# A change to a kernel

A Trainium2 kernel in Tile. Each change is traced through the code before it is run; then its result is given, and at the end why.

## The inputs

From the reference program:

~~~python
D_MODEL = 1024
BATCH = 1
SEQ = 1024
DEPTH = 1
DEC_BATCH = 1
DEC_SEQ = 64
PAST_LEN = 128
CHUNK = 64
PLE_DIM = 256
W_A = D_MODEL
N_BLOCKS_A = 16
BLOCK_A = W_A // N_BLOCKS_A
CONV_W = 4
LRU_C = 8.0
N_HEADS_B = 16
HEAD_DIM = 64
W_B = N_HEADS_B * HEAD_DIM
Q_BLOCK = 128
N_BRANCH = 2
D_IN_TOTAL = 2 * W_A + 4 * W_B + N_HEADS_B + N_BRANCH * D_MODEL
EPS = 1e-6
kernel_name = "hawk_fox_parallel_stream_step"
_drawn_inputs = setup_inputs
def setup_inputs(seed: int = 0) -> dict:
    key = jax.random.key(seed)
    ks = jax.random.split(key, 32)
    f32 = jnp.float32
    nrm = lambda k, shape, s=1.0: (jax.random.normal(k, shape, f32) * s)
    u_a = jax.random.uniform(ks[20], (DEPTH, W_A), f32, minval=0.9, maxval=0.999)
    a0 = u_a ** (1.0 / LRU_C)
    return {
        "x_prompt": nrm(ks[0], (BATCH, SEQ, D_MODEL)),
        "x_sample": nrm(ks[1], (DEC_BATCH, DEC_SEQ, D_MODEL)),
        "p_prompt": nrm(ks[2], (DEPTH, BATCH, SEQ, PLE_DIM)),
        "p_sample": nrm(ks[3], (DEPTH, DEC_BATCH, DEC_SEQ, PLE_DIM)),
        "cache_k": nrm(ks[4], (DEPTH, DEC_BATCH, PAST_LEN, N_HEADS_B, HEAD_DIM)),
        "cache_v": nrm(ks[5], (DEPTH, DEC_BATCH, PAST_LEN, N_HEADS_B, HEAD_DIM)),
        "cache_logf": jax.nn.log_sigmoid(3.0 + nrm(ks[6], (DEPTH, DEC_BATCH, PAST_LEN, N_HEADS_B))),
        "state_h": nrm(ks[7], (DEPTH, DEC_BATCH, W_A), 0.5),
        "state_conv": nrm(ks[8], (DEPTH, DEC_BATCH, CONV_W - 1, W_A)),
        "w_in": nrm(ks[9], (DEPTH, D_MODEL, D_IN_TOTAL), D_MODEL ** -0.5),
        "conv_w": nrm(ks[10], (DEPTH, CONV_W, W_A), 0.5),
        "conv_b": nrm(ks[11], (DEPTH, W_A), 0.01),
        "w_rg_a": nrm(ks[12], (DEPTH, N_BLOCKS_A, BLOCK_A, BLOCK_A), BLOCK_A ** -0.5),
        "b_rg_a": nrm(ks[13], (DEPTH, W_A), 0.01),
        "w_rg_x": nrm(ks[14], (DEPTH, N_BLOCKS_A, BLOCK_A, BLOCK_A), BLOCK_A ** -0.5),
        "b_rg_x": nrm(ks[15], (DEPTH, W_A), 0.01),
        "a_param": jnp.log(a0) - jnp.log1p(-a0),
        "b_f": 3.0 + nrm(ks[16], (DEPTH, N_HEADS_B), 0.5),
        "w_branch": nrm(ks[17], (DEPTH, N_BRANCH, W_A, D_MODEL), W_A ** -0.5),
        "w_o": nrm(ks[18], (DEPTH, D_MODEL, D_MODEL), D_MODEL ** -0.5),
        "g_pre": 1.0 + nrm(ks[19], (DEPTH, D_MODEL), 0.01),
        "g_post": 1.0 + nrm(ks[21], (DEPTH, D_MODEL), 0.01),
        "w_ple_gate": nrm(ks[22], (DEPTH, D_MODEL, D_MODEL), D_MODEL ** -0.5),
        "w_ple_proj": nrm(ks[23], (DEPTH, PLE_DIM, D_MODEL), PLE_DIM ** -0.5),
        "g_ple": 1.0 + nrm(ks[24], (DEPTH, D_MODEL), 0.01),
    }
def setup_inputs(seed=0):
    import zlib
    import numpy as np
    out = dict(_drawn_inputs(seed))
    spreads = {}
    factors = {'cache_logf': 14.419,
     'b_rg_a': 46.096,
     'b_rg_x': 42.548,
     'g_pre': 5.664,
     'g_post': 42.057,
     'g_ple': 64.0,
     'state_conv': 2.946,
     'conv_b': 5.969}
    for name, (base, spread) in spreads.items():
        noise = np.random.default_rng([zlib.crc32(name.encode()), seed]).standard_normal(out[name].shape)
        drawn = base * np.exp(spread * noise) if base else spread * noise
        out[name] = __import__('jax').numpy.asarray(drawn.astype(out[name].dtype))
    for name, factor in factors.items():
        out[name] = (out[name] * factor).astype(out[name].dtype)
    return out
~~~

## The kernel

This version passes the check below. Parts that the changes do not touch are left out, as marked.

~~~python
from collections import deque
import concourse.bass as bass
import concourse.tile as tile
from concourse import mybir
F32 = mybir.dt.float32
F32R = mybir.dt.float32r
AF = mybir.ActivationFunctionType
ALU = mybir.AluOpType
AX = mybir.AxisListType
P = 128
D = 1024
KT = D // P
SEQ = 1024
DEC = 64
T = SEQ + DEC
NBLK = SEQ // P
PAST = 128
NH = 16
HD = 64
NP = NH // 2
PLE = 256
EPS = 1e-6
NEG = -1e30
C_XA, C_GA, C_Q, C_K, C_V, C_GB, C_FL, C_MA, C_MB = (
    0, 1024, 2048, 3072, 4096, 5120, 6144, 6160, 7184)
CH = [(0, 364), (364, 364), (728, 360)]
VCH = [(0, 346), (346, 346), (692, 348)]
W_SC = 1092
GC = 364
LAT_S0, LAT_S1, LAT_T, LAT_V = 2500.0, 3200.0, 2500.0, 1500.0
AHEAD = 4000
WAKE = 32
GA_EARLY = (1, 3, 5)
LN1P = [1.0 / 15, 1.0 / 13, 1.0 / 11, 1.0 / 9, 1.0 / 7, 1.0 / 5, 1.0 / 3]
class Pool:
    def __init__(self, tc, **kw):
        self.guard = tc.tile_pool(**kw)
        self.pool = self.guard.__enter__()
    def tile(self, *a, **kw):
        return self.pool.tile(*a, **kw)
    def close(self):
        self.guard.__exit__(None, None, None)
def hybrid_step(tc, a, o):
    nc = tc.nc
    PSUM = bass.MemoryType.PSUM
    act, dve, pool, pe, sp = nc.scalar, nc.vector, nc.gpsimd, nc.tensor, nc.sync
    def sb(name, bufs=1, side=None):
        kw = {"side": side} if side else {}
        return Pool(tc, name=name, bufs=bufs, reuse_waits="tile", **kw)
    def ps(name, bufs=1):
        return Pool(tc, name=name, bufs=bufs, space=PSUM, reuse_waits="tile")
    def f(ap):
        return ap.bitcast(F32)
    def copy_act(out, in_, scale=1.0):
        act.activation(out=out, in_=in_, func=AF.Copy, scale=scale)
    def sub(eng, out, in0, in1):
        eng.tensor_tensor(out=out, in0=in0, in1=in1, op=ALU.subtract)
    dram = Pool(tc, name="dram", bufs=1, space=bass.MemoryType.DRAM)
    d_rows = dram.tile([NH, 6, SEQ], F32, name="d_rows")
    d_cs = dram.tile([2, NH, PAST + DEC], F32, name="d_cs")
    d_ma = dram.tile([KT, P, T], F32, name="d_ma")
    d_mb = dram.tile([KT, P, T], F32, name="d_mb")
    d_y = dram.tile([NP, P, T], F32, name="d_y")
    d_gb = dram.tile([KT, P, T], F32, name="d_gb")
    d_ga = dram.tile([KT, P, T], F32, name="d_ga")
    d_mix = dram.tile([KT, P, T], F32, name="d_mix")
    cst = sb("cst")
    warm = cst.tile([P, 1], F32, name="warm")
    dve.memset(warm[:, :], 1.0)
    act.activation(out=warm[:, :], in_=warm[:, :], func=AF.Sqrt)
    ident = cst.tile([P, P], F32, name="ident")
# ... lines 72 to 74 left out
    mask = cst.tile([P, P], F32, name="mask")
# ... lines 76 to 78 left out
    mask_s = cst.tile([P, PAST + DEC], F32, name="mask_s")
# ... lines 80 to 84 left out
    head_of = cst.tile([2, P], F32, name="head_of")
# ... lines 86 to 90 left out
    ones = cst.tile([P, PAST + DEC], F32, name="ones")
    pool.memset(ones[:, :], 1.0)
    vt = cst.tile([P, 96], F32, name="vt")
    sp4 = cst.tile([P, KT], F32, name="sp4")
    nsp8 = cst.tile([P, KT], F32, name="nsp8")
    fin = cst.tile([P, 8, KT], F32, name="fin")
    small = sb("small", bufs=2)
    def tiny(n, name, w=1, tag=None):
        return small.tile([P, w], F32, name=name, tag=tag or name)[:n, :]
    def rstd_of(ss, out, scale, tmp=None):
        n = ss.shape[0]
        v, y, t = tmp or [tiny(n, f"r_{c}") for c in "vyt"]
        dve.tensor_scalar(out=v, in0=ss, scalar1=scale, scalar2=EPS, op0=ALU.mult, op1=ALU.add)
        act.activation(out=y, in_=v, func=AF.Sqrt)
        dve.reciprocal(out=y, in_=y)
        dve.tensor_tensor(out=t, in0=y, in1=y, op=ALU.mult)
        dve.tensor_tensor(out=t, in0=t, in1=v, op=ALU.mult)
        dve.tensor_scalar(out=t, in0=t, scalar1=-0.5, scalar2=1.5, op0=ALU.mult, op1=ALU.add)
        dve.tensor_tensor(out=out, in0=y, in1=t, op=ALU.mult)
    def half_log1p_exp_neg_abs(pl, x, w, name):
        e, s, q = (pl.tile([P, w], F32, name=f"{name}_{k}")[:, :] for k in "esq")
# ... lines 112 to 122 left out
    def three(out, ah, al, bh, bl, start, stop):
        pe.matmul(out, ah, bh, start=start, stop=False)
        pe.matmul(out, ah, bl, start=False, stop=False)
        pe.matmul(out, al, bh, start=False, stop=stop)
    def passes(out, pairs):
        for i, ((ah, al), (bh, bl)) in enumerate(pairs):
            three(out, ah, al, bh, bl, i == 0, i == len(pairs) - 1)
    def passes_half(out, pairs):
        n = len(pairs)
        for i, (xhl, (bh, bl)) in enumerate(pairs):
            if i == 0:
                pe.matmul(out, xhl, bh, start=True, stop=False)
            pe.matmul(out[:DEC, :], xhl[:, :DEC], bl, start=False, stop=False)
            if i > 0:
                pe.matmul(out, xhl, bh, start=False, stop=(i == n - 1))
    def panel_steps(pl, wh, wl, xs, evac, chunks=CH):
        for c, (t0, n) in enumerate(chunks):
            acc = pl.tile([P, 512], F32, name="acc", tag="acc")
            for k in range(KT):
                three(acc[:, :n], wh[:, k, :], wl[:, k, :], xs[k][0][:, t0:t0 + n], xs[k][1][:, t0:t0 + n],
                      k == 0, k == KT - 1)
                if k == KT - 1:
                    evac(c, t0, n, acc[:, :n])
                yield
    def run(steps):
        for _ in steps:
            pass
# ... lines 150 to 153 left out
    wpool = sb("wpool", bufs=2)
# ... lines 155 to 167 left out
    def choose():
        if qk_left and may_project[0](qk_left[0]) and len(gates) <= n_gates - 2:
            p = qk_left.popleft()
            ks, qs_ = (w_in[:, c + p * P:c + (p + 1) * P] for c in (C_K, C_Q))
            return [(ks, ("k", p)), (qs_, ("q", p))]
        if gates:
            src, dst = gates.popleft()
            return [(src, ("r", dst))]
        if not qk_left and later:
            return [later.popleft()]
        return []
    def fetch(src, tag):
        raw = wpool.tile([P, KT, P], F32, name="wraw")
        tc.keep_in_program_order(sp.dma_start(raw[:, :, :], src.rearrange("(k p) n -> p k n", p=P)))
        ahead.append([tag, raw, None])
    chosen = deque()
    def look_ahead():
        while len(ahead) < 2:
            if not chosen:
                chosen.extend(choose())
            if not chosen:
                return
            fetch(*chosen.popleft())
    def split_next(eng):
        if ahead and ahead[0][2] is None:
            raw = ahead[0][1]
            wh = wpool.tile([P, KT, P], F32R, name="wh")
            wl = wpool.tile([P, KT, P], F32R, name="wl")
            copy_act(wh[:, :, :], raw[:, :, :])
            sub(eng, wl[:, :, :], raw[:, :, :], f(wh[:, :, :]))
            ahead[0][2] = (wh, wl)
    def panel(eng=None):
        look_ahead()
        if not ahead:
            return None
        split_next(eng or dve)
        tag, _, w = ahead.popleft()
        look_ahead()
        split_next(eng or dve)
        return tag, w
    def spill(dst, t0, n, z):
        s = wpool.tile([P, GC], F32, name="st")
        copy_act(s[:, :n], z)
        act.dma_start(dst[:, t0:t0 + n], s[:, :n])
    mm = ps("mm", bufs=2)
    xpool = sb("xpool")
    XH = [xpool.tile([P, 4, T], F32R, name=f"xh{g}") for g in range(2)]
    XL = [xpool.tile([P, 4, T], F32R, name=f"xl{g}") for g in range(2)]
    xs = [(XH[k // 4][:, k % 4, :], XL[k // 4][:, k % 4, :]) for k in range(KT)]
# ... lines 217 to 220 left out
    fl = flp.tile([P, NBLK + 1, NH], F32, name="fl")
    lp = flp.tile([P, NH], F32, name="lp")
    g_pre = p1.tile([P, D], F32, name="g_pre")
    bf = p1.tile([P, NH], F32, name="bf")
    x_src = [(a["x_prompt"][b * P:(b + 1) * P, :], P, b * P) for b in range(NBLK)]
    x_src.append((a["x_sample"], DEC, SEQ))
    wvh = p1.tile([P, KT, 1040], F32R, name="wvh")
    wvl = p1.tile([P, KT, 1040], F32R, name="wvl")
    wf_raw = p1.tile([P, KT, NH], F32, name="wf_raw")
    xsl = p1.tile([P, KT, P], F32R, name="xsl")
    x_in = []
    x_nm = {}
    def load_x(b):
        src, n, _ = x_src[b]
        t = p1.tile([P, D], F32, name="x_in", tag="x_in", bufs=2)
        sp.dma_start(t[:n, :], src)
        x_in.append(t)
    raws = {}
    def load_wv(k):
        if k in (3, 4):
            raw = wpool.tile([P, KT, P], F32, name="wraw").rearrange("p k n -> p (k n)")
        else:
            raw = p1.tile([P, D], F32, name="wv_raw", tag="wv_raw", bufs=3)
        sp.dma_start(raw[:, :], w_in[k * P:(k + 1) * P, C_V:C_V + D])
        raws[k] = raw
    def split_wv(k):
        raw = raws.pop(k)
        copy_act(wvh[:, k, :D], raw[:, :])
        c = VCH[-1][0] if k else 0
        if k:
            sub(dve, wvl[:, k, :c], raw[:, :c], f(wvh[:, k, :c]))
        sub(pool, wvl[:, k, c:D], raw[:, c:], f(wvh[:, k, c:D]))
    def square_x(b):
        _, n, t0 = x_src[b]
        x = x_in[b]
        xn = p1.tile([P, D], F32, name="xn", tag="xn", bufs=1)
        ss = tiny(n, "ss")
        act.activation(out=xn[:n, :], in_=x[:n, :], func=AF.Square, accum_out=ss)
        x_nm[b] = xn, ss
    def rstd_x(b):
        r = tiny(x_src[b][1], "r_r")
        rstd_of(x_nm[b][1], r, 1.0 / D)
        x_nm[b] = x_nm[b][0], r
    def scale_x(b):
        _, n, _ = x_src[b]
        x = x_in[b]
        xn, r = x_nm[b]
        for c in (slice(0, D // 2), slice(D // 2, D)):
            dve.scalar_tensor_tensor(out=xn[:n, c], in0=x[:n, c], scalar=r, in1=g_pre[:n, c],
                                     op0=ALU.mult, op1=ALU.mult)
        x_nm[b] = xn
    def norm_x(b):
        square_x(b)
        rstd_x(b)
        scale_x(b)
    def turn_x(b):
        _, n, t0 = x_src[b]
        xn = x_nm.pop(b)
        for g in range(2):
            tp = p1t.tile([P, 4, P], F32, name="tp", tag="tp")
# ... lines 281 to 298 left out
    wake = p1t.tile([P, 512], F32, name="wake", tag="tp")
    for _ in range(WAKE):
# ... lines 301 to 320 left out
    vec = p1.tile([96, P], F32, name="vec")
    at = 0
# ... lines 323 to 326 left out
    V_CW, V_CB, V_BA, V_BX, V_AP, V_H0, V_HIST = 0, 32, 40, 48, 56, 64, 72
    pool.memset(fl[:, NBLK, :], 0.0)
    def weights(k, c):
        c0, w = VCH[c]
        return wvh[:, k, c0:c0 + w], wvl[:, k, c0:c0 + w]
    def evac_v(b, c, acc):
        _, n, t0 = x_src[b]
# ... lines 334 to 336 left out
        v_sb = p1.tile([P, VCH[-1][1]], F32, name="v_sb", tag="v_sb", bufs=2)
        copy_act(v_sb[:n, :wv], acc[:n, :wv])
        if b == NBLK:
            lo = p1.tile([DEC, VCH[-1][1]], F32, name="v_lo", tag="v_lo", bufs=1)
# ... lines 341 to 347 left out
    pair = [[p1v.tile([P, 512], F32, name="vacc", tag="vacc") for _ in VCH]]
    pair.append([p1v.tile([P, 512], F32, name="vacc", tag="vacc"),
                 mm.tile([P, 512], F32, name="acc", tag="acc"), mm.tile([P, 512], F32, name="acc", tag="acc")])
    def rows(b, ks):
        for k in ks:
            xh, xl = (t[:, b * P:(b + 1) * P] for t in xs[k])
            for p in range(3):
                for c, (_, w) in enumerate(VCH):
                    wh, wl = weights(k, c)
                    pe.matmul(pair[b][c][:, :w], xl if p == 2 else xh, wl if p == 1 else wh,
                              start=(k == 0 and p == 0), stop=(k == KT - 1 and p == 2))
# ... lines 359 to 374 left out
    for b in range(2, NBLK + 1):
        _, n, t0 = x_src[b]
# ... lines 377 to 380 left out
        for c, (_, w) in enumerate(VCH):
            acc = p1v.tile([P, 512], F32, name="vacc", tag="vacc")
# ... lines 383 to 390 left out
        if b == 2:
            vt_p = p1t.tile([P, 4, P], F32, name="vt_p", tag="tp")
# ... lines 393 to 399 left out
    tri = p1b.tile([P, P], F32, name="tri")
# ... lines 401 to 405 left out
    hl = half_log1p_exp_neg_abs(p1b, fl2, nfl, "ls")
    lf = p1b.tile([P, NBLK + 1, NH], F32, name="lf")
# ... lines 408 to 412 left out
    def gate_panel():
        (_, dst), w = panel()
        run(panel_steps(mm, *w, xs, lambda c, t0, n, z: spill(dst, t0, n, z)))
    gate_panel()
    nb = NBLK * NH
    cum_p = p1t.tile([P, 512], F32, name="cum_p", tag="tp")
    pe.matmul(cum_p[:, :nb], tri[:, :], lf2[:, :nb], start=True, stop=True)
    tot_p = p1v.tile([P, 512], F32, name="tot_p", tag="vacc")
    pe.matmul(tot_p[:, :nb], ones[:, :P], lf2[:, :nb], start=True, stop=True)
    cs_p = p1v.tile([P, 512], F32, name="cs_p", tag="vacc")
    pe.matmul(cs_p[:, :NH], tri[:, :], lp[:, :], start=True, stop=True)
    cs_p2 = p1v.tile([P, 512], F32, name="cs_p2", tag="vacc")
    pe.matmul(cs_p2[:DEC, :NH], ones[:, :DEC], lp[:, :], start=True, stop=False)
    pe.matmul(cs_p2[:DEC, :NH], tri[:DEC, :DEC], lf[:DEC, NBLK, :], start=False, stop=True)
    off = p1b.tile([P, NBLK, NH], F32, name="off")
# ... lines 428 to 430 left out
    cum = p1b.tile([P, NBLK, NH], F32, name="cum")
    cum2 = cum.rearrange("p b h -> p (b h)")
    dve.tensor_tensor(out=cum2, in0=cum_p[:, :nb], in1=off.rearrange("p b h -> p (b h)"), op=ALU.add)
    cs = p1b.tile([P, 2, NH], F32, name="cs")
# ... lines 435 to 437 left out
    for half in range(2):
        ct = p1t.tile([P, 512], F32, name="ct", tag="tp")
        for j in range(4):
            pe.transpose(ct[:NH, j * P:(j + 1) * P], cum[:, half * 4 + j, :], ident[:, :])
        cr = p1b.tile([NH, 6, 512], F32R, name="cr", tag="cr", bufs=2)
# ... lines 443 to 449 left out
    cs_t = p1v.tile([P, 512], F32, name="cs_t", tag="vacc")
    pe.transpose(cs_t[:NH, :PAST], cs[:, 0, :], ident[:, :])
    pe.transpose(cs_t[:NH, PAST:PAST + DEC], cs[:DEC, 1, :], ident[:DEC, :DEC])
    cs_r = p1b.tile([NH, 2, PAST + DEC], F32, name="cs_r")
# ... lines 454 to 458 left out
    neg = p1b.tile([P, KT], F32, name="neg")
# ... lines 460 to 471 left out
    qs = p2.tile([P, P], F32, name="qs")
    pool.memset(qs[:, :], 0.0)
    diag = [tuple(p2.tile([P, 512], F32R, name=f"diag{i}{s}") for s in "hl") for i in range(2)]
# ... lines 475 to 481 left out
    def spent(ns):
        now[0] += ns
    def project_k(p):
        for j in range(2):
            h = 2 * p + j
            t = {n: p2.tile([P, SEQ], F32R, name=n, tag=n, bufs=3) for n in ("q1", "q2", "k1", "k2")}
# ... lines 488 to 490 left out
        k_t[p] = p2.tile([P, T], F32, name="k_t", tag="k_t", bufs=1)
        def evac(c, t0, n, z):
            m = min(n, SEQ - t0)
            copy_act(k_t[p][:, t0:t0 + n], z)
            for j in range(2):
                t, zj = heads[2 * p + j], z[j * HD:(j + 1) * HD, :m]
                copy_act(t["k1"][:HD, t0:t0 + m], zj)
                sub(dve, t["k2"][:HD, t0:t0 + m], zj, f(t["k1"][:HD, t0:t0 + m]))
            if c == len(CH) - 1:
                for j in range(2):
                    t = heads[2 * p + j]
                    sp.dma_start(f(t["k1"][HD:, :]), f(t["k1"][:HD, :]))
        return evac
    def project_q(p):
        def evac(c, t0, n, z):
            m = min(n, SEQ - t0)
            for j in range(2):
                t, zj = heads[2 * p + j], z[j * HD:(j + 1) * HD, :m]
                copy_act(t["q1"][:HD, t0:t0 + m], zj, HD ** -0.5)
                dve.scalar_tensor_tensor(out=t["q1"][HD:, t0:t0 + m], in0=zj, scalar=HD ** -0.5,
                                         in1=f(t["q1"][:HD, t0:t0 + m]), op0=ALU.mult, op1=ALU.subtract)
            if m < n:
                for j in range(2):
                    js = slice(j * HD, (j + 1) * HD)
                    copy_act(qs[js, js], z[js, m:n], HD ** -0.5)
            if c == len(CH) - 1:
                for j in range(2):
                    t = heads[2 * p + j]
                    sp.dma_start(f(t["q2"][:HD, :]), f(t["q1"][:HD, :]))
                qk_at[p] = now[0] + 5000.0
# ... lines 521 to 541 left out
    def load_v(p):
        raw = p2.tile([P, NBLK, P], F32, name="v_raw", tag="v_raw", bufs=1)
        sp.dma_start(raw[:, :, :], o["v_prompt"][:, p * P:(p + 1) * P].rearrange("(b q) d -> q b d", q=P))
        for j in range(2):
            vv = p2.tile([P, NBLK, 2, HD], F32R, name="vv", tag="vv", bufs=3)
            src = raw[:, :, j * HD:(j + 1) * HD]
            pool.tensor_copy(vv[:, :, 0, :], src)
            sub(pool, vv[:, :, 1, :], src, f(vv[:, :, 0, :]))
            heads_v[2 * p + j] = vv
    heads_v = {}
    smp = {}
    def load_sample(p):
        cols = slice(p * P, (p + 1) * P)
        L = PAST + DEC
        t = {n: p2.tile(s, F32, name=n, tag=n, bufs=1) for n, s in
             (("kc", [P, P]), ("vc", [P, P]), ("vn", [DEC, P]), ("ckr", [2, L]), ("cqr", [1, P]))}
        sp.dma_start(t["kc"][:, :], a["cache_k"][:, cols])
        sp.dma_start(t["vc"][:, :], a["cache_v"][:, cols])
        sp.dma_start(t["vn"][:, :], o["v_sample"][:, cols])
        sp.dma_start(t["ckr"][:, :], d_cs[1, 2 * p:2 * p + 2, :])
        sp.dma_start(t["cqr"].rearrange("o (h t) -> o h t", h=2), d_cs[0:1, 2 * p:2 * p + 2, PAST:])
        smp[p] = t
    def scores(h, q2, par, pr):
# ... lines 565 to 569 left out
        s = p2s.tile([P, 1024 if big else 512], F32, name="s2" if big else "s1", tag="s2" if big else "s1")
# ... lines 571 to 596 left out
    def turn(u, g, q2, pr):
        tp = p2t.tile([P, 512], F32, name="tp2", tag="tp2")
# ... lines 599 to 604 left out
        else:
            th = p2.tile([P, 512], F32R, name="th", tag="th", bufs=2)
            tl = p2.tile([P, 512], F32R, name="tl", tag="tl", bufs=2)
# ... lines 608 to 616 left out
    def values(u, g, h, q2):
        vv = heads_v[h]
        if g == 0:
            pvs[u] = p2v.tile([P, 512], F32, name="pv", tag="pv")
# ... lines 621 to 629 left out
        if g == q2:
            lo = p2.tile([HD, 256], F32, name="lo", tag="lo", bufs=1)
            y = p2.tile([HD, 256], F32, name="y", tag="y", bufs=2)
# ... lines 633 to 636 left out
    def keys_out(p, g):
        bs = range(4 * g, min(4 * g + 4, NBLK + 1))
        tp = p2t.tile([P, 512], F32, name="tpk", tag="tp2")
        st = p2.tile([P, 512], F32, name="k_st", tag="k_st", bufs=1)
# ... lines 641 to 652 left out
    LS = PAST + DEC
    def sample_keys(p):
        t = smp[p]
        t["ks"] = p2.tile([P, LS], F32, name="ks", tag="ks", bufs=1)
        tp = p2t.tile([P, 512], F32, name="tps", tag="tp2")
        pe.transpose(tp[:, :P], t["kc"][:, :], ident[:, :])
        spent(109.0)
        copy_act(t["ks"][:, :PAST], tp[:, :P])
        pool.tensor_copy(t["ks"][:, PAST:], k_t[p][:, SEQ:])
    def sample_scores(p):
        t = smp[p]
        s = p2s.tile([P, 512], F32, name="s1", tag="s1")
# ... lines 665 to 672 left out
        pr = t["pr"] = p2.tile([P, LS], F32, name="prs", tag="prs", bufs=1)
# ... lines 674 to 676 left out
    def sample_turn(p):
        t = smp[p]
        pr = t["pr"]
        tp = p2t.tile([P, 512], F32, name="tps2", tag="tp2")
        pe.transpose(tp[:, :P], pr[:, :PAST], ident[:, :])
        pe.transpose(tp[:DEC, P:2 * P], pr[:, PAST:], ident[:, :])
        spent(218.0)
        pt = t["pt"] = p2.tile([P, 2, P], F32, name="pts", tag="pts", bufs=1)
        copy_act(pt[:, 0, :], tp[:, :P])
        copy_act(pt[:DEC, 1, :], tp[:DEC, P:2 * P])
    def sample_values(p):
        t = smp.pop(p)
        pv = p2v.tile([P, 512], F32, name="pvs", tag="pv")
        pe.matmul(pv[:, :P], t["vc"][:, :], t["pt"][:, 0, :], start=True, stop=False)
        pe.matmul(pv[:, :P], t["vn"][:, :], t["pt"][:DEC, 1, :], start=False, stop=True)
        spent(440.0)
        ys = p2.tile([P, DEC], F32, name="ys", tag="ys", bufs=1)
        for j in range(2):
            js = slice(j * HD, (j + 1) * HD)
            dve.tensor_copy(ys[js, :], pv[js, js])
        sp.dma_start(d_y[p][:, SEQ:], ys[:, :])
    units = [(h, q2) for h in range(NH) for q2 in (0, 3, 1, 2)]
    U = len(units)
    UP = 8
# ... lines 701 to 745 left out
    def go(step):
        kind, x, i = step
        if kind == "s":
            h, q2 = units[x]
            big = q2 >= 2
            if i == 0:
                prs[x] = [p2.tile([P, 1024 if big else 512], F32, name="pb" if big else "pm",
# ... lines 753 to 777 left out
        else:
            sample_values(x)
            v_free[0] = now[0] + LAT_V
            if x + 1 < NP:
                load_sample(x + 1)
        if kind in ("t", "ko", "sk", "st"):
            t_free.popleft()
            t_free.append(now[0] + LAT_T)
            due[step] = now[0] + LAT_T
        done.add(step)
    def buffers_free(p):
        return p == 0 or all(x in done for x in (("s", UP * (p - 1) + 3, 1), ("ss", p - 1, 0), ("ko", p - 1, 2)))
    may_project[0] = lambda p: p == 0 or ("s", UP * (p - 1), 0) in done
    load_v(0)
    load_sample(0)
    fill = filler()
    while s_q or t_q or v_q:
        best = None
        for q in (s_q, v_q, t_q):
            if q:
                at = ready(q[0])
                if at is not None and at <= now[0]:
                    best = q
                    break
        if best is not None:
            go(best.popleft())
        elif not next(fill, False):
            at, best = min((r, i) for i, r in ((i, ready(q[0])) for i, q in enumerate((s_q, v_q, t_q)) if q)
                           if r is not None)
            now[0] = max(now[0], at)
    run(fill)
    p2v.close()
    p2t.close()
    p2s.close()
    p2.close()
    mm.close()
    mm = ps("mm8", bufs=8)
    ypool = sb("ypool", side="right")
    ya = [(ypool.tile([P, T], F32R, name=f"yah{k}"), ypool.tile([P, T], F32R, name=f"yal{k}")) for k in range(KT)]
    p3 = sb("p3")
    xps, us, gws = {}, {}, {}
    def cv(v, k):
        return vt[:, v + k:v + k + 1]
    def recur_in(k):
        raw = wpool.tile([P, GC], F32, name="st")[:, :2 * P].rearrange("p (i n) -> p i n", i=2)
        gh = p3.tile([P, 2, P], F32R, name="g_h")
        gl = p3.tile([P, 2, P], F32R, name="g_l")
        pool.memset(raw[:, :, :], 0.0)
        for i, name in enumerate(("w_rg_a", "w_rg_x")):
            for j in range(2):
                js = slice(j * HD, (j + 1) * HD)
                sp.dma_start(raw[js, i, js], a[name][2 * k + j])
        xp = p3.tile([P, W_SC + 3], F32, name="xp")
        pool.memset(xp[:, 0:3], 0.0)
        pool.memset(xp[:, W_SC + 2:W_SC + 3], 0.0)
        hist = vt[:, V_HIST:V_HIST + 24].rearrange("p (j k) -> p j k", k=KT)
        pool.tensor_copy(xp[:, SEQ + 3:SEQ + 6], hist[:, :, k])
        def evac(c, t0, n, z):
            m = min(n, SEQ - t0)
            copy_act(xp[:, t0 + 3:t0 + 3 + m], z[:, :m])
            if m < n:
                copy_act(xp[:, SEQ + 6:SEQ + 6 + DEC], z[:, m:n])
        tag, w = panel()
        assert tag == ("x", k)
        run(panel_steps(mm, *w, xs, evac))
        xps[k] = xp, raw, gh, gl
    def convolve(k):
        xp, raw, gh, gl = xps.pop(k)
        copy_act(gh[:, :, :], raw[:, :, :])
        sub(pool, gl[:, :, :], raw[:, :, :], f(gh[:, :, :]))
        pool.tensor_copy(fin[:, 0:3, k], xp[:, SEQ:SEQ + 3])
        pool.tensor_copy(fin[:, 3:6, k], xp[:, W_SC - 1:W_SC + 2])
        u = p3.tile([P, W_SC], F32, name="u")
        dve.tensor_scalar(out=u[:, :], in0=xp[:, 0:W_SC], scalar1=cv(V_CW, k), scalar2=cv(V_CB, k),
                          op0=ALU.mult, op1=ALU.add)
        for tap in range(1, 4):
            dve.scalar_tensor_tensor(out=u[:, :], in0=xp[:, tap:tap + W_SC], scalar=cv(V_CW + tap * KT, k),
                                     in1=u[:, :], op0=ALU.mult, op1=ALU.add)
        uh = p3.tile([P, W_SC], F32R, name="uh")
        ul = p3.tile([P, W_SC], F32R, name="ul", tag="ul")
        copy_act(uh[:, :], u[:, :])
        sub(dve, ul[:, :], u[:, :], f(uh[:, :]))
        us[k], gws[k] = (u, uh, ul), (gh, gl)
    def recur(k):
        col = slice(k, k + 1)
        (u, uh, ul), (gh, gl) = us.pop(k), gws.pop(k)
        r = p3.tile([P, W_SC], F32, name="r")
        x = p3.tile([P, W_SC], F32, name="x")
        for i, dst, bias in ((1, x, V_BX), (0, r, V_BA)):
            for c in range(3):
                cs_ = slice(c * GC, (c + 1) * GC)
                acc = mm.tile([P, 512], F32, name="gacc", tag="acc")
                three(acc[:, :GC], gh[:, i, :], gl[:, i, :], uh[:, cs_], ul[:, cs_], True, True)
                act.activation(out=dst[:, cs_], in_=acc[:, :GC], func=AF.Sigmoid, bias=cv(bias, k))
        e = p3.tile([P, W_SC], F32, name="e")
        act.activation(out=e[:, :], in_=r[:, :], func=AF.Exp, scale=nsp8[:, col])
        act.activation(out=r[:, :], in_=r[:, :], func=AF.Tanh, scale=sp4[:, col])
        pool.tensor_tensor(out=x[:, :], in0=x[:, :], in1=u[:, :], op=ALU.mult)
        q = p3.tile([P, W_SC], F32, name="q")
        act.activation(out=q[:, :], in_=r[:, :], func=AF.Sqrt)
        dve.scalar_tensor_tensor(out=r[:, :], in0=e[:, :], scalar=1.0, in1=r[:, :], op0=ALU.add, op1=ALU.mult)
        dve.tensor_scalar(out=r[:, :], in0=r[:, :], scalar1=-1.0, scalar2=1.0, op0=ALU.mult, op1=ALU.add)
        dve.scalar_tensor_tensor(out=q[:, :], in0=e[:, :], scalar=1.0, in1=q[:, :], op0=ALU.add, op1=ALU.mult)
        dve.tensor_tensor(out=x[:, :], in0=x[:, :], in1=q[:, :], op=ALU.mult)
        pool.memset(r[:, SEQ:SEQ + 3], 0.0)
        pool.tensor_copy(x[:, SEQ + 2:SEQ + 3], cv(V_H0, k))
        dve.tensor_tensor_scan(out=e[:, :], data0=r[:, :], data1=x[:, :], initial=0.0, op0=ALU.mult, op1=ALU.add)
        pool.tensor_copy(fin[:, 6, col], e[:, SEQ - 1:SEQ])
        pool.tensor_copy(fin[:, 7, col], e[:, W_SC - 2:W_SC - 1])
        states[k] = e
    states, silus = {}, {}
    def own_gate(k):
        sg = silus[k] = p3.tile([P, T], F32, name="sg")
        def evac(c, t0, n, z):
            c_ = slice(t0, t0 + n)
            act.activation(out=sg[:, c_], in_=z, func=AF.Sigmoid)
            dve.tensor_tensor(out=sg[:, c_], in0=z, in1=sg[:, c_], op=ALU.mult)
        if k in GA_EARLY:
            sp.dma_start(sg[:, :], d_ga[k])
            for t0, n in CH:
                s = wpool.tile([P, GC], F32, name="st")
                act.activation(out=s[:, :n], in_=sg[:, t0:t0 + n], func=AF.Sigmoid)
                dve.tensor_tensor(out=sg[:, t0:t0 + n], in0=s[:, :n], in1=sg[:, t0:t0 + n], op=ALU.mult)
            return
        tag, w = panel()
        assert tag == ("g", k)
        run(panel_steps(mm, *w, xs, evac))
    def recur_out(k):
        e, sg = states.pop(k), silus.pop(k)
        dve.tensor_tensor(out=sg[:, :SEQ], in0=e[:, :SEQ], in1=sg[:, :SEQ], op=ALU.mult)
        dve.tensor_tensor(out=sg[:, SEQ:], in0=e[:, SEQ + 3:SEQ + 3 + DEC], in1=sg[:, SEQ:], op=ALU.mult)
        copy_act(ya[k][0][:, :], sg[:, :])
        sub(dve, ya[k][1][:, :], sg[:, :], f(ya[k][0][:, :]))
    class Held:
        def __init__(self, want, xs):
            got, self.w = panel()
            assert got == want
            self.xs = xs
            self.accs = [mm.tile([P, 512], F32, name="held", tag="acc") for _ in CH]
        def part(self, ks, evac=None):
            for c, (t0, n) in enumerate(CH):
                for k in ks:
                    three(self.accs[c][:, :n], self.w[0][:, k, :], self.w[1][:, k, :],
                          self.xs[k][0][:, t0:t0 + n], self.xs[k][1][:, t0:t0 + n], k == 0, k == KT - 1)
                if evac:
                    evac(c, t0, n, self.accs[c][:, :n])
    recur_in(0)
    convolve(0)
    for k in range(KT - 1):
        recur_in(k + 1)
        with tc.high_priority(AHEAD):
            convolve(k + 1)
        with tc.high_priority(AHEAD):
            recur(k)
        own_gate(k)
        recur_out(k)
    k = KT - 1
    own_gate(k)
    with tc.high_priority(AHEAD):
        recur(k)
    recur_out(k)
    first = [Held(("a", 0), ya)]
    first[0].part(range(k))
    first.append(Held(("a", 1), ya))
    first[1].part(range(k))
    p3.close()
    xpool.close()
    ybpool = sb("ybpool")
    yb = [tuple(ybpool.tile([P, T], F32R, name=f"yb{i}{k}") for i in "hl") for k in range(KT)]
    p4 = sb("p4", bufs=2)
    def branch_b(k):
        t = p4.tile([P, T], F32, name="yb_in")
        z = p4.tile([P, T], F32, name="gb_in")
        s = p4.tile([P, T], F32, name="gb_s", bufs=1)
        sp.dma_start(t[:, :], d_y[k])
        sp.dma_start(z[:, :], d_gb[k])
        act.activation(out=s[:, :], in_=z[:, :], func=AF.Sigmoid)
        pool.tensor_tensor(out=t[:, :], in0=t[:, :], in1=z[:, :], op=ALU.mult)
        dve.tensor_tensor(out=t[:, :], in0=t[:, :], in1=s[:, :], op=ALU.mult)
        h, l = yb[k]
        copy_act(h[:, :], t[:, :])
        sub(dve, l[:, :], t[:, :], f(h[:, :]))
    def gate_in(pl, src):
        g = pl.tile([P, T], F32, name="gate", tag="gate", bufs=2)
        sp.dma_start(g[:, :], src)
        act.activation(out=g[:, :], in_=g[:, :], func=AF.Sigmoid)
        return g
    g_next = gate_in(p4, d_ma[0])
    for of in range(KT):
# ... lines 967 to 969 left out
        def evac_a(c, t0, n, z):
            s = wpool.tile([P, GC], F32, name="st")
            dve.tensor_tensor(out=s[:, :n], in0=z, in1=g[:, t0:t0 + n], op=ALU.mult)
            sp.dma_start(d_mix[of][:, t0:t0 + n], s[:, :n])
        if of < 2:
            first[of].part([KT - 1], evac_a)
        else:
            tag, w = panel()
            assert tag == ("a", of)
            run(panel_steps(mm, *w, ya, evac_a))
        branch_b(of)
        if of == 2:
            ft_p = mm.tile([P, 512], F32, name="ft_p", tag="acc")
            pe.transpose(ft_p[:64, :P], fin.rearrange("p s k -> p (s k)"), ident[:, :])
            ft = p4.tile([64, P], F32, name="ft", bufs=1)
            dve.tensor_copy(ft[:, :], ft_p[:64, :P])
            at = 0
            for name, n in (("conv_prompt", 24), ("conv_sample", 24), ("h_prompt", 8), ("h_sample", 8)):
                sp.dma_start(o[name], ft[at:at + n, :])
                at += n
    p4.close()
    ypool.close()
    NQ = 4
    QW = D // NQ
    wq0 = sb("wq0", side="right")
    mxpool = sb("mxpool", side="right")
    p5 = sb("p5")
    mix = [tuple(mxpool.tile([P, T], F32R, name=f"mx{i}{of}") for i in "hl") for of in range(KT)]
    def mix_in(of):
        g = gate_in(p5, d_mb[of])
        m = p5.tile([P, T], F32, name="ma_in", tag="ma_in", bufs=2)
        sp.dma_start(m[:, :], d_mix[of])
        return g, m
    def quarter(pl, raws, src, q):
        wh = pl.tile([P, KT, QW], F32R, name="wqh", tag="wqh")
        wl = pl.tile([P, KT, QW], F32R, name="wql", tag="wql")
        for i in range(2):
            ks_ = slice(4 * i, 4 * i + 4)
            raw = raws.tile([P, KT, P], F32, name="wraw", tag="wraw", bufs=2).rearrange("p (k a) n -> p k (a n)", a=2)
            sp.dma_start(raw, src[4 * i * P:(4 * i + 4) * P, q * QW:(q + 1) * QW].rearrange("(k p) n -> p k n", p=P))
            copy_act(wh[:, ks_, :], raw)
            sub(dve, wl[:, ks_, :], raw, f(wh[:, ks_, :]))
        return wh, wl
    m_next = mix_in(0)
    wo = []
    for of in range(KT):
# ... lines 1016 to 1018 left out
        def evac_b(c, t0, n, z):
            s = wpool.tile([P, GC], F32, name="st")
            c_ = slice(t0, t0 + n)
            dve.tensor_tensor(out=s[:, :n], in0=z, in1=g[:, c_], op=ALU.mult)
            dve.tensor_tensor(out=s[:, :n], in0=s[:, :n], in1=ma_[:, c_], op=ALU.add)
            copy_act(mix[of][0][:, c_], s[:, :n])
            sub(dve, mix[of][1][:, c_], s[:, :n], f(mix[of][0][:, c_]))
        tag, w = panel()
        assert tag == ("b", of)
# ... lines 1028 to 1038 left out
    hs = [hpool.tile([P, D], F32, name=f"h{b}") for b in range(NBLK + 1)]
    ssq = hpool.tile([P, NBLK + 1, NQ], F32, name="ssq")
    pool.memset(ssq[DEC:, NBLK, :], 1.0)
    rs6 = hpool.tile([P, 4, NBLK + 1], F32, name="rs6")
    g_post = hpool.tile([P, D], F32, name="g_post")
    sp.dma_start(g_post[:, :], a["g_post"].partition_broadcast(P))
    wo.append(quarter(wq, p6, a["w_o"], 1))
    mxs = p6.tile([P, KT, P], F32R, name="mxs")
# ... lines 1047 to 1051 left out
    def load_pin(b):
        _, n, t0 = x_src[b]
        pin = pins[b] = tpool.tile([P, PLE], F32, name="pe_in", tag="pe_in", bufs=2)
        sp.dma_start(pin[:n, :], a["p_prompt"][t0:t0 + n, :] if b < NBLK else a["p_sample"])
    def turn_h(b, pl, psum):
        n = x_src[b][1]
        pin = pins.pop(b)
        th = pl.tile([P, 10, P], F32R, name="hth", tag="hth")
        tl = pl.tile([P, 10, P], F32R, name="htl", tag="htl")
        for g in range(3):
            ks_ = range(4 * g, min(4 * g + 4, 10))
            tp = psum.tile([P, 4, P], F32, name="tp7", tag="acc")
# ... lines 1064 to 1073 left out
    def rstd_post(b0, b1):
        v, y, t, r = (rs6[:, i, b0:b1] for i in range(4))
        dve.tensor_reduce(out=r, in_=ssq[:, b0:b1, :], axis=AX.X, op=ALU.add)
        rstd_of(r, r, 1.0 / D, (v, y, t))
    x_res = {}
    def load_res(b, pl):
        src, n, _ = x_src[b]
        x = x_res[b] = pl.tile([P, D], F32, name="x6", tag="x6")
        sp.dma_start(x[:n, :], src)
    def post_norm(b):
        n = x_src[b][1]
        hb, x = hs[b][:n, :], x_res.pop(b)
        dve.scalar_tensor_tensor(out=hb, in0=hb, scalar=rs6[:n, 3, b:b + 1], in1=g_post[:n, :],
                                 op0=ALU.mult, op1=ALU.mult)
        dve.tensor_tensor(out=hb, in0=hb, in1=x[:n, :], op=ALU.add)
# ... lines 1089 to 1092 left out
    for q in range(NQ):
# ... lines 1094 to 1102 left out
        for b in range(NBLK + 1):
            _, n, t0 = x_src[b]
            acc = mm.tile([P, 512], F32, name="acc6", tag="acc")
# ... lines 1106 to 1110 left out
            else:
                passes_half(acc[:, :QW], [(mxs[:, k, :], pairs[k]) for k in range(KT)])
                lo = p6.tile([DEC, QW], F32, name="lo6")
                copy_act(lo[:, :], acc[DEC:, :QW])
                dve.tensor_tensor(out=hs[b][:n, qc], in0=acc[:n, :QW], in1=lo[:, :], op=ALU.add)
            jk = p6.tile([P, QW], F32, name="junk", tag="junk", bufs=1)
# ... lines 1117 to 1131 left out
    pr_raw = p7.tile([P, 2, D], F32, name="pr_raw", bufs=1)
    wph = p7.tile([P, 2, D], F32R, name="wph", bufs=1)
    wpl = p7.tile([P, 2, D], F32R, name="wpl", bufs=1)
# ... lines 1135 to 1138 left out
    g_ple = p7.tile([P, D], F32, name="g_ple", bufs=1)
    sp.dma_start(g_ple[:, :], a["g_ple"].partition_broadcast(P))
    load_res(B7[3], p7)
    def product(b, acc, k0, pairs):
        th, tl = ops[b]
        _, n, _ = x_src[b]
        if n == P:
            passes(acc, [((th[:, k0 + k, :], tl[:, k0 + k, :]), w) for k, w in enumerate(pairs)])
            return acc
        passes_half(acc, [(th[:, k0 + k, :], w) for k, w in enumerate(pairs)])
        lo = p7.tile([DEC, QW], F32, name="lo7")
        copy_act(lo[:, :], acc[DEC:, :])
        dve.tensor_tensor(out=lo[:, :], in0=acc[:n, :], in1=lo[:, :], op=ALU.add)
        return lo
    def gate_q(b, ple, q):
        n = x_src[b][1]
        acc = mm.tile([P, 512], F32, name="acc7", tag="acc")
        z = product(b, acc[:, :QW], 0, [(wg[q][0][:, k, :], wg[q][1][:, k, :]) for k in range(KT)])
        act.activation(out=ple[:n, q * QW:(q + 1) * QW], in_=z[:n, :], func=AF.Sigmoid)
    def proj_q(b, ple, q):
        n = x_src[b][1]
        qc = slice(q * QW, (q + 1) * QW)
        acc = mm.tile([P, 512], F32, name="acc7p", tag="acc")
        z = product(b, acc[:, :QW], KT, [(wph[:, k, qc], wpl[:, k, qc]) for k in range(2)])
        return lambda: dve.tensor_tensor(out=ple[:n, qc], in0=z[:n, :], in1=ple[:n, qc], op=ALU.mult)
    def y_out(b):
        _, n, t0 = x_src[b]
        return o["y_prompt"][t0:t0 + n, :] if b < NBLK else o["y_sample"]
    def finish(b, ple):
        n = x_src[b][1]
        pb = ple[:n, :]
        for q in range(NQ):
            proj_q(b, ple, q)()
        jk = p7.tile([P, D], F32, name="junk7", bufs=1)
        ss, r = tiny(n, "ss"), tiny(n, "r_r")
        act.activation(out=jk[:n, :], in_=pb, func=AF.Square, accum_out=ss)
        rstd_of(ss, r, 1.0 / D)
        dve.scalar_tensor_tensor(out=pb, in0=pb, scalar=r, in1=g_ple[:n, :], op0=ALU.mult, op1=ALU.mult)
        dve.tensor_tensor(out=pb, in0=pb, in1=hs[b][:n, :], op=ALU.add)
        sp.dma_start(y_out(b), pb)
    ples = [None] * len(B7)
    for i7, b in enumerate(B7[:-1]):
        ples[i7] = p7.tile([P, D], F32, name="ple")
# ... lines 1182 to 1195 left out
    ple = p7.tile([P, D], F32, name="ple")
    pg = p7.tile([P, D], F32, name="junk7", bufs=1)
    ss4 = p7.tile([P, NQ], F32, name="ss4")
    times = [proj_q(b, ple, q) for q in range(NQ)]
    for q in range(NQ):
# ... lines 1201 to 1204 left out
        sq = p7.tile([P, QW], F32, name="lo7s", bufs=1)
# ... lines 1206 to 1225 left out
_VIEWS = {
# ... lines 1227 to 1233 left out
_OUTS = [
# ... lines 1235 to 1242 left out
def kernel(**inputs):
# ... lines 1244 to 1247 left out
    arrays, ins, outs = {}, {}, {}
    for name, shape in _VIEWS.items():
        x = _np.ascontiguousarray(inputs[name]).reshape(shape)
        arrays[f"in_{name}"] = x
        ins[name] = nc.dram_tensor(f"in_{name}", shape, mybir.dt.from_np(x.dtype), kind="ExternalInput").ap()
    for name, shape, _ in _OUTS:
        outs[name] = nc.dram_tensor(f"out_{name}", shape, F32, kind="ExternalOutput").ap()
# ... lines 1255 to 1259 left out
~~~

## The check

Each version is built for the chip and then run in the instruction-level simulator with its race detector on. The run must end, and the outputs must be finite and agree with the reference within bounds. A version can fail by a data race, a semaphore race, a deadlock, NaN or inf, wrong values, a read of memory that it has not written, or a refusal by the build. The simulator fills memory that was never written with NaN and refuses most reads of bytes that still belong to an earlier tile. Tile gives a tile its slot at its first write; tiles of one tag take their slots in the order in which the code first writes them, while other ready work may be reordered; a deadlock over slots is found when the kernel is built.

## Change 1, to the kernel above

~~~diff
--- before.py
+++ after.py
@@ -813,11 +813,14 @@
     mm.close()
     mm = ps("mm8", bufs=8)
     ypool = sb("ypool", side="right")
-    ya = [(ypool.tile([P, T], F32R, name=f"yah{k}"), ypool.tile([P, T], F32R, name=f"yal{k}")) for k in range(KT)]
+    ya = [tuple(ypool.tile([P, T if k < 5 or (k, i) == (5, "h") else W_SC], F32R, name=f"ya{i}{k}") for i in "hl") for k in range(KT)]
     p3 = sb("p3")
-    xps, us, gws = {}, {}, {}
+    xps, us, gws, sig, eq, silus, outs = {}, {}, {}, {}, {}, {}, {}
     def cv(v, k):
         return vt[:, v + k:v + k + 1]
+    lent = {"x": ya[7][0], "r": ya[7][1], "u": ya[6][0], "e": ya[6][1], "q": ya[5][1], "sg": ya[5][0]}
+    def room(name, k):
+        return f(lent[name][:, :]) if k in (1, 3, 5) else p3.tile([P, T if name == "sg" else W_SC], F32, name=name)[:, :]
     def recur_in(k):
         raw = wpool.tile([P, GC], F32, name="st")[:, :2 * P].rearrange("p (i n) -> p i n", i=2)
         gh = p3.tile([P, 2, P], F32R, name="g_h")
@@ -839,75 +842,92 @@
                 copy_act(xp[:, SEQ + 6:SEQ + 6 + DEC], z[:, m:n])
         tag, w = panel()
         assert tag == ("x", k)
-        run(panel_steps(mm, *w, xs, evac))
         xps[k] = xp, raw, gh, gl
+        return panel_steps(mm, *w, xs, evac)
+    def chunk(steps):
+        for _ in range(KT):
+            next(steps)
     def convolve(k):
         xp, raw, gh, gl = xps.pop(k)
         copy_act(gh[:, :, :], raw[:, :, :])
         sub(pool, gl[:, :, :], raw[:, :, :], f(gh[:, :, :]))
         pool.tensor_copy(fin[:, 0:3, k], xp[:, SEQ:SEQ + 3])
         pool.tensor_copy(fin[:, 3:6, k], xp[:, W_SC - 1:W_SC + 2])
-        u = p3.tile([P, W_SC], F32, name="u")
-        dve.tensor_scalar(out=u[:, :], in0=xp[:, 0:W_SC], scalar1=cv(V_CW, k), scalar2=cv(V_CB, k),
+        u = room("u", k)
+        dve.tensor_scalar(out=u, in0=xp[:, 0:W_SC], scalar1=cv(V_CW, k), scalar2=cv(V_CB, k),
                           op0=ALU.mult, op1=ALU.add)
         for tap in range(1, 4):
-            dve.scalar_tensor_tensor(out=u[:, :], in0=xp[:, tap:tap + W_SC], scalar=cv(V_CW + tap * KT, k),
-                                     in1=u[:, :], op0=ALU.mult, op1=ALU.add)
+            dve.scalar_tensor_tensor(out=u, in0=xp[:, tap:tap + W_SC], scalar=cv(V_CW + tap * KT, k),
+                                     in1=u, op0=ALU.mult, op1=ALU.add)
+        us[k], gws[k] = u, (gh, gl)
+    def split_u(k):
+        u = us[k]
         uh = p3.tile([P, W_SC], F32R, name="uh")
         ul = p3.tile([P, W_SC], F32R, name="ul", tag="ul")
-        copy_act(uh[:, :], u[:, :])
-        sub(dve, ul[:, :], u[:, :], f(uh[:, :]))
-        us[k], gws[k] = (u, uh, ul), (gh, gl)
-    def recur(k):
-        col = slice(k, k + 1)
+        copy_act(uh[:, :], u)
+        sub(dve, ul[:, :], u, f(uh[:, :]))
+        us[k] = u, uh, ul
+    def gate(k):
         (u, uh, ul), (gh, gl) = us.pop(k), gws.pop(k)
-        r = p3.tile([P, W_SC], F32, name="r")
-        x = p3.tile([P, W_SC], F32, name="x")
+        x, r = room("x", k), room("r", k)
         for i, dst, bias in ((1, x, V_BX), (0, r, V_BA)):
             for c in range(3):
                 cs_ = slice(c * GC, (c + 1) * GC)
                 acc = mm.tile([P, 512], F32, name="gacc", tag="acc")
                 three(acc[:, :GC], gh[:, i, :], gl[:, i, :], uh[:, cs_], ul[:, cs_], True, True)
                 act.activation(out=dst[:, cs_], in_=acc[:, :GC], func=AF.Sigmoid, bias=cv(bias, k))
-        e = p3.tile([P, W_SC], F32, name="e")
-        act.activation(out=e[:, :], in_=r[:, :], func=AF.Exp, scale=nsp8[:, col])
-        act.activation(out=r[:, :], in_=r[:, :], func=AF.Tanh, scale=sp4[:, col])
-        pool.tensor_tensor(out=x[:, :], in0=x[:, :], in1=u[:, :], op=ALU.mult)
-        q = p3.tile([P, W_SC], F32, name="q")
-        act.activation(out=q[:, :], in_=r[:, :], func=AF.Sqrt)
-        dve.scalar_tensor_tensor(out=r[:, :], in0=e[:, :], scalar=1.0, in1=r[:, :], op0=ALU.add, op1=ALU.mult)
-        dve.tensor_scalar(out=r[:, :], in0=r[:, :], scalar1=-1.0, scalar2=1.0, op0=ALU.mult, op1=ALU.add)
-        dve.scalar_tensor_tensor(out=q[:, :], in0=e[:, :], scalar=1.0, in1=q[:, :], op0=ALU.add, op1=ALU.mult)
-        dve.tensor_tensor(out=x[:, :], in0=x[:, :], in1=q[:, :], op=ALU.mult)
+        pool.tensor_tensor(out=x, in0=x, in1=u, op=ALU.mult)
+        sig[k] = x, r
+    def decay(k):
+        x, r = sig[k]
+        col = slice(k, k + 1)
+        e = room("e", k)
+        act.activation(out=e, in_=r, func=AF.Exp, scale=nsp8[:, col])
+        act.activation(out=r, in_=r, func=AF.Tanh, scale=sp4[:, col])
+        eq[k] = e
+    def root(k):
+        q = room("q", k)
+        act.activation(out=q, in_=sig[k][1], func=AF.Sqrt)
+        eq[k] = eq[k], q
+    def state(k):
+        col = slice(k, k + 1)
+        (x, r), (e, q) = sig.pop(k), eq.pop(k)
+        dve.scalar_tensor_tensor(out=r, in0=e, scalar=1.0, in1=r, op0=ALU.add, op1=ALU.mult)
+        dve.tensor_scalar(out=r, in0=r, scalar1=-1.0, scalar2=1.0, op0=ALU.mult, op1=ALU.add)
+        dve.scalar_tensor_tensor(out=q, in0=e, scalar=1.0, in1=q, op0=ALU.add, op1=ALU.mult)
+        dve.tensor_tensor(out=x, in0=x, in1=q, op=ALU.mult)
         pool.memset(r[:, SEQ:SEQ + 3], 0.0)
         pool.tensor_copy(x[:, SEQ + 2:SEQ + 3], cv(V_H0, k))
-        dve.tensor_tensor_scan(out=e[:, :], data0=r[:, :], data1=x[:, :], initial=0.0, op0=ALU.mult, op1=ALU.add)
+        dve.tensor_tensor_scan(out=e, data0=r, data1=x, initial=0.0, op0=ALU.mult, op1=ALU.add)
         pool.tensor_copy(fin[:, 6, col], e[:, SEQ - 1:SEQ])
         pool.tensor_copy(fin[:, 7, col], e[:, W_SC - 2:W_SC - 1])
-        states[k] = e
-    states, silus = {}, {}
+        sg = silus.pop(k)
+        y = outs[k] = r if k in (1, 3, 5) else sg
+        eng = dve if k == KT - 1 else pool
+        eng.tensor_tensor(out=y[:, :SEQ], in0=e[:, :SEQ], in1=sg[:, :SEQ], op=ALU.mult)
+        eng.tensor_tensor(out=y[:, SEQ:T], in0=e[:, SEQ + 3:SEQ + 3 + DEC], in1=sg[:, SEQ:T], op=ALU.mult)
+    def split_y(k):
+        y = outs.pop(k)[:, :T]
+        copy_act(ya[k][0][:, :T], y)
+        sub(dve, ya[k][1][:, :T], y, f(ya[k][0][:, :T]))
     def own_gate(k):
-        sg = silus[k] = p3.tile([P, T], F32, name="sg")
+        sg = silus[k] = room("sg", k)
         def evac(c, t0, n, z):
             c_ = slice(t0, t0 + n)
             act.activation(out=sg[:, c_], in_=z, func=AF.Sigmoid)
             dve.tensor_tensor(out=sg[:, c_], in0=z, in1=sg[:, c_], op=ALU.mult)
         if k in GA_EARLY:
-            sp.dma_start(sg[:, :], d_ga[k])
-            for t0, n in CH:
-                s = wpool.tile([P, GC], F32, name="st")
-                act.activation(out=s[:, :n], in_=sg[:, t0:t0 + n], func=AF.Sigmoid)
-                dve.tensor_tensor(out=sg[:, t0:t0 + n], in0=s[:, :n], in1=sg[:, t0:t0 + n], op=ALU.mult)
-            return
+            sp.dma_start(sg[:, :T], d_ga[k])
+            return None
         tag, w = panel()
         assert tag == ("g", k)
-        run(panel_steps(mm, *w, xs, evac))
-    def recur_out(k):
-        e, sg = states.pop(k), silus.pop(k)
-        dve.tensor_tensor(out=sg[:, :SEQ], in0=e[:, :SEQ], in1=sg[:, :SEQ], op=ALU.mult)
-        dve.tensor_tensor(out=sg[:, SEQ:], in0=e[:, SEQ + 3:SEQ + 3 + DEC], in1=sg[:, SEQ:], op=ALU.mult)
-        copy_act(ya[k][0][:, :], sg[:, :])
-        sub(dve, ya[k][1][:, :], sg[:, :], f(ya[k][0][:, :]))
+        return panel_steps(mm, *w, xs, evac)
+    def early_gate(k):
+        sg = silus[k]
+        for t0, n in CH:
+            s = wpool.tile([P, GC], F32, name="st")
+            act.activation(out=s[:, :n], in_=sg[:, t0:t0 + n], func=AF.Sigmoid)
+            dve.tensor_tensor(out=sg[:, t0:t0 + n], in0=s[:, :n], in1=sg[:, t0:t0 + n], op=ALU.mult)
     class Held:
         def __init__(self, want, xs):
             got, self.w = panel()
@@ -921,22 +941,69 @@
                           self.xs[k][0][:, t0:t0 + n], self.xs[k][1][:, t0:t0 + n], k == 0, k == KT - 1)
                 if evac:
                     evac(c, t0, n, self.accs[c][:, :n])
-    recur_in(0)
+    seq = tc.manual_schedule(engines={act.engine, dve.engine})
+    seq.__enter__()
+    run(recur_in(0))
+    xa = recur_in(1)
     convolve(0)
-    for k in range(KT - 1):
-        recur_in(k + 1)
-        with tc.high_priority(AHEAD):
-            convolve(k + 1)
-        with tc.high_priority(AHEAD):
-            recur(k)
-        own_gate(k)
-        recur_out(k)
+    split_u(0)
+    run(xa)
+    for k in range(0, KT - 2, 2):
+        gate(k)
+        convolve(k + 1)
+        ga = own_gate(k)
+        chunk(ga)
+        split_u(k + 1)
+        chunk(ga)
+        if k:
+            state(k - 1)
+        run(ga)
+        if k:
+            split_y(k - 2)
+        own_gate(k + 1)
+        xa = recur_in(k + 2)
+        chunk(xa)
+        chunk(xa)
+        if k:
+            split_y(k - 1)
+        run(xa)
+        gate(k + 1)
+        convolve(k + 2)
+        early_gate(k + 1)
+        xa = recur_in(k + 3)
+        decay(k)
+        chunk(xa)
+        split_u(k + 2)
+        decay(k + 1)
+        chunk(xa)
+        root(k)
+        root(k + 1)
+        state(k)
+        run(xa)
     k = KT - 1
-    own_gate(k)
-    with tc.high_priority(AHEAD):
-        recur(k)
-    recur_out(k)
+    gate(k - 1)
+    convolve(k)
+    ga = own_gate(k - 1)
+    decay(k - 1)
+    root(k - 1)
+    chunk(ga)
+    split_u(k)
+    state(k - 1)
+    run(ga)
+    split_y(k - 3)
+    gate(k)
+    ga = own_gate(k)
+    state(k - 2)
+    decay(k)
+    root(k)
+    split_y(k - 1)
+    chunk(ga)
+    split_y(k - 2)
+    run(ga)
     first = [Held(("a", 0), ya)]
+    state(k)
+    split_y(k)
+    seq.__exit__(None, None, None)
     first[0].part(range(k))
     first.append(Held(("a", 1), ya))
     first[1].part(range(k))
~~~

### Trace

1. The hunks in order.
   - `ya`: tiles (5,"l"), (6,·) and (7,·) widen from 1088 to 1092 columns, 5 × 16 = 80 bytes per partition.
   - `lent`/`room`: odd k in (1,3,5) use `ya[5..7]` as x, r, u, e, q, sg. Even k and 7 use `p3` tiles.
   - `recur_in` returns a generator. `chunk` advances it 8 steps.
   - `convolve` splits into `convolve`/`split_u`. `recur` splits into `gate`/`decay`/`root`/`state`. `recur_out` becomes the tail of `state` (products on `pool`, or `dve` for 7) plus `split_y`. `own_gate` returns a generator. `early_gate` is new.
   - The driver is rewritten under `tc.manual_schedule(engines={act.engine, dve.engine})`.

2. Space. A sum is skipped because the growth is small.

3. Do the panels arrive in the order asserted? The old order was x0, x1, g0, x2, x3, g2, x4, x5, g4, x6, x7, g6, g7. The new driver calls `recur_in(0)`, `recur_in(1)`, `own_gate(0)`, `recur_in(2)`, `recur_in(3)`, then k=2: g2, x4, x5, then k=4: g4, x6, x7, and the tail g6, g7. Since `own_gate(1,3,5)` returns before `panel()`, the order is equal and `assert tag == ...` holds.

4. Do the generators run out? `panel_steps` yields 3 × 8 = 24 times. At most two `chunk` calls precede a `run`, so no `StopIteration` arises. The evacuation is called before the eighth yield, so one `chunk` evacuates exactly one chunk: columns 0..363, then 364..727, then 728..1087.

5. Does `wh` (2 slots) hold? Each `panel()` splits the next weight while the current one is in use. Every previous generator is run out before the next `panel()`: `run(recur_in(0))` precedes `recur_in(1)`, `run(ga)` precedes `recur_in(k + 2)`, and `run(xa)` precedes the next.

6. `xp` has one slot. `xa = recur_in(1)` emits `pool.memset(xp[:, 0:3], 0.0)` before `convolve(0)` reads the old `xp`. Can it block? The memset waits for reads in `convolve(0)`, which are on `dve` and `pool`. `pool` is not in the manual set, so its ready instructions may go first. On `act`, the first write of the new `xp` is in `run(xa)`, after `convolve(0)` and `split_u(0)`. No cycle is shown. Later, `recur_in(k + 3)` follows `convolve(k + 2)`, and `recur_in(k + 2)` follows `convolve(k + 1)`.

7. Other one-slot tags. `uh`/`ul`: `split_u(k + 1)` follows `gate(k)`. `u` even: `convolve(2)` follows `gate(0)`, whose pool product is the last reader. `g_h`: `convolve(k + 1)` follows `gate(k)`. `x`, `r`, `e`, `q` even: `state(k)` ends before `gate(k + 2)`. For 7, `gate(7)` follows `state(6)`. All are in forward order.

8. `split_y(1)` reads it before `gate(3)` rewrites r. `own_gate(3)` loads `ya[5][0]` after `state(1)`, and `convolve(3)` writes `ya[6][0]` after `gate(1)`. In the tail `state(5)` precedes `split_y(6)` and `split_y(5)`, so e5 in `ya[6][1]`, q5 and sg5 are dead. `split_y(7)` comes after r5 was read. These lifetimes hold.

9. `sg` for even k. `p3 = sb("p3")` gives bufs=1, and `room` passes `name="sg"`, so the tiles of 0, 2, 4, 6 and 7 share one slot. Trip k=0: sg0 is written by `own_gate(0)`; `state(0)` sets `outs[0] = sg`, so sg0 also holds y0. Its last reader is `split_y(0)`: `copy_act(ya[k][0][:, :T], y)` on `act`, and the `sub` on `dve`.

10. Trip k=2: `ga = own_gate(k)` and `chunk(ga)` emit `act.activation(out=sg[:, c_], in_=z, func=AF.Sigmoid)`, the first write of sg2. It needs the slot of sg0. The readers of sg0 come later: `run(ga)` and then `if k: split_y(k - 2)`. Could the scheduler move `split_y(0)` forward? `act` and `dve` are both named in `manual_schedule`, so their instructions keep the written order. The `act` copy of `split_y(0)` stands behind the `act` sigmoid, and the sigmoid waits for that copy to release the slot. That is a cycle on every schedule, present again at k=4 (sg4 against sg2) and in the tail (`split_y(k - 3)` = `split_y(4)` after g6's chunks).

11. Does any earlier line free sg0? `state(1)` at k=2 touches `ya[5][0]` only. The product of `state(0)` writes in place into sg0 and does not end it. Trip k=0 has no earlier sg tile, and `split_y(0)` is called nowhere else. In the tail `split_y(k - 1)` does stand before g7's chunk, which is the order a single slot needs. The cycle therefore starts at k=2.

12. Second place: the tail for 6. After `ga = own_gate(k - 1)` one `chunk(ga)` has written columns 0..363 of sg6. Then `state(k - 1)` multiplies `e[:, :SEQ]` by `sg[:, :SEQ]`, and `run(ga)` comes after it. Columns 364..1087 are read before their writes in this tile, and later overwritten by the evacuations. This would be an unwritten read, or stale bytes of sg4, but only if the kernel were built and run.

13. Operand legality. The `pool` products read SBUF only, with both inputs in SBUF. PSUM is read only by `act` and `dve`, as the Trainium skill's PSUM page requires. Nothing refuses here.

14. Weighing. Step 12 is a certain fault in program order, but it shows in the simulator. Step 10 is a slot cycle on `act` in program order, found when the kernel is built, so it comes first. The forecast is that the build will report a deadlock over the `sg` slot.

Verdict before the run: it deadlocks (chance of passing: 3 in 100).

### Result

The version deadlocked.

~~~text
DeadlockException: Deadlock detected!
Tile xp_11178 (needed by I-11179, InstMemset from kernel.py::834) is waiting for a slot of tag 'xp' (without tag= or offset=, a tile's tag is its name) of pool 'p3' (bufs=1); all of that tag's slots are held by xp_11030.
Tile sg_10916 (needed by I-10948, InstActivation from kernel.py::917) is waiting for a slot of tag 'sg' (without tag= or offset=, a tile's tag is its name) of pool 'p3' (bufs=1); all of that tag's slots are held by sg_10516.
If the tiles on a line above must be live at the same time, raise bufs= for their tag or give some of them another tag.
  line 1322, in kernel: with tile.TileContext(nc) as tc:
~~~

## Trying a fix

Step 10 found this: sg_10916 is trip 2's `sg`, its sigmoid I-10948 is line 917, and sg_10516 awaits `split_y(0)`. The `xp` line likely follows, with `convolve(4)` stuck behind it. Repairs must split before each even gate's first chunk and also mend step 12's early `state(6)`.

~~~diff
--- before.py
+++ after.py
@@ -953,4 +953,6 @@
         convolve(k + 1)
         ga = own_gate(k)
+        if k:
+            split_y(k - 2)
         chunk(ga)
         split_u(k + 1)
@@ -959,6 +961,4 @@
             state(k - 1)
         run(ga)
-        if k:
-            split_y(k - 2)
         own_gate(k + 1)
         xa = recur_in(k + 2)
@@ -987,9 +987,9 @@
     decay(k - 1)
     root(k - 1)
+    split_y(k - 3)
     chunk(ga)
     split_u(k)
+    run(ga)
     state(k - 1)
-    run(ga)
-    split_y(k - 3)
     gate(k)
     ga = own_gate(k)
~~~

Every `sg` tile is now split before its successor's first sigmoid, and `state(6)` reads `sg` after all three chunks. `state(6)` still precedes `gate(7)`, so x and r keep forward order, and panel order and space are unchanged. `split_y(0)`, `split_y(2)` and `split_y(4)` write tiles that are not lent. The remaining risk is a hidden fault in the lent F32R tiles or in the early memset of `xp`; it looks small. Chance of passing: 85 in 100.

The patched version was refused by the build.

~~~text
DOES NOT COMPILE: [INTERNAL_ERROR] [NCC_INLA001] Unhandled exception with message: === BIR verification failed ===
Reason: Instruction output is consumed by FP32r matmult I-12036 but is not rounded to FP32r
Instruction: I-10748
Opcode: TensorTensor
Instruction Source: (TensorTensor: I-10748)Source Kernel "kernel:"File "kernel.py",line 930
Output index: 0
Argument AP:
Access Pattern: [[1088,128],[1,364]]
Offset: 0
Memory Location: {yah5_10257}@SB<0,203072>(128x4352)#Internal DebugInfo: <yah5_10257||[128, 1088]>
[cut]
~~~

### A second try, on top of the first

The first fault is gone: no deadlock is reported, and a fault it hid now shows. The message, cut at its end, says that TensorTensor I-10748, line 930, writes unrounded to `yah5_10257`, which FP32r matmult I-12036 consumes. Its first 364 columns are the first chunk of `early_gate(1)`; `sg` there is `f(ya[5][0])`. `f` changes only the view, so plain F32 results enter an F32R tile that the branch matmuls read. The setting line is `lent`; x, r, u, e and q lent from `ya[5][1]`, `ya[6]` and `ya[7]` slip alike. Rounding would erase the low part that `split_u` needs. A repair has to lend the bytes, not the tile: F32 tiles under the ya tiles' tags, whose final F32R tiles are first written by `split_y`. Mending `room` covers all six.

~~~diff
--- before.py
+++ after.py
@@ -819,7 +819,10 @@
     def cv(v, k):
         return vt[:, v + k:v + k + 1]
-    lent = {"x": ya[7][0], "r": ya[7][1], "u": ya[6][0], "e": ya[6][1], "q": ya[5][1], "sg": ya[5][0]}
+    lent = {"x": "yah7", "r": "yal7", "u": "yah6", "e": "yal6", "q": "yal5", "sg": "yah5"}
     def room(name, k):
-        return f(lent[name][:, :]) if k in (1, 3, 5) else p3.tile([P, T if name == "sg" else W_SC], F32, name=name)[:, :]
+        w = T if name == "sg" else W_SC
+        if k in (1, 3, 5):
+            return ypool.tile([P, w], F32, name=f"{name}_y", tag=lent[name])[:, :]
+        return p3.tile([P, w], F32, name=name)[:, :]
     def recur_in(k):
         raw = wpool.tile([P, GC], F32, name="st")[:, :2 * P].rearrange("p (i n) -> p i n", i=2)
~~~

Only `split_y` now writes the F32R tiles, and it rounds through `copy_act` and `sub`. Slot sizes do not grow. Each tag has one slot and four tiles, such as x1, x3, x5 and `yah7`; every last use precedes the next first write: `split_y(3)` before `gate(5)`, `state(5)` before `split_y(6)`. The risk is that the ya tiles are created first though written last, or another hidden refusal or race. Chance of passing: 80 in 100.

The patched version passed the check.

The patched version passed, so its operand order, slots and rounding satisfy the build and simulator; it was not run on a chip. The first patch ends the slot cycle. The last patch only meets the build's rounding check: by the code the same values go to the same slots, and the matmuls already read only what `split_y` had rounded, so it changes which tile the build sees written and not what is computed. The first try's "Repairs must split" is too strict: a second `sg` slot would also break the cycle, if the space allows it, and was not tried. They give up `state(6)` standing among gate 6's chunks; no run tested that move alone.

## Why change 1 failed

Before the change, `recur_out(k)` consumed `sg` before the next `own_gate`, and `act` and `dve` were not pinned to the written order.

`f` changes the view and not the tile. Sharing a tag lends the same bytes to separate tiles, so the F32 writes belong to tiles that no FP32r matmul reads. Before the change these temporaries were `p3` tiles of their own, and `ya` received only the outputs of `copy_act` and `sub`.

On a chip. The build stops while the instructions are being ordered, so no program exists and nothing reaches a chip.

The trace in hindsight. The forecast of a deadlock was right. Steps 9 and 10 decided it.

Step 11 is false in "touches `ya[5][0]` only": `state(1)` also uses x, r, e and q in `ya[7][0]`, `ya[7][1]`, `ya[6][1]` and `ya[5][1]`. The slot argument stands.

Step 13 is false in "Nothing refuses here": it checked the memories of the operands but not the rounding of F32 writes into F32R tiles. Step 8 holds on lifetimes, which is a separate question from what the build accepts in a tile.

The question in step 10, whether the scheduler could move `split_y(0)` forward, is settled by the build error for this case. Step 12's second fault was not run; the patched version lacks it, since `state(k - 1)` follows `run(ga)` in the tail.

To carry over. When a change pins engines to written order and splits a step into stages, check for each one-slot tag that the last reader of the old tile, including a result kept in place in it, is written before any instruction on a pinned engine that needs the next tile; the `xp` memset of `recur_in(1)`, on the unpinned `pool`, may stand before `convolve(0)`. When F32 scratch borrows the space of an F32R matmul operand, share the slot through a tag and not the tile through a bitcast.
